# A change to a kernel

A Trainium2 kernel in raw Bass. Each change is traced through the code before it is run; then its result is given, and at the end why.

## The inputs

From the reference program:

~~~python
D_MODEL = 1024
BATCH = 1
SEQ = 512
DEPTH = 2
CHUNK = 64
EPS = 1e-6
ROPE_THETA = 10000.0
MASK_VALUE = -1e30
A_HEADS = 8
A_KV_HEADS = 2
A_HEAD_DIM = 64
A_WIDTH = A_HEADS * A_HEAD_DIM
A_KV_WIDTH = A_KV_HEADS * A_HEAD_DIM
WINDOW = 128
WINDOW_CHUNKS = WINDOW // CHUNK
B_GROUPS = 8
B_GROUP_DIM = 64
B_WIDTH = B_GROUPS * B_GROUP_DIM
B_BLOCK = 128
C_HEADS = 4
C_KEY_DIM = 128
C_VAL_DIM = 128
C_WIDTH = C_HEADS * C_KEY_DIM
N_BRANCH = 3
BRANCH_WIDTH = 512
IN_SIZES = (A_WIDTH, A_KV_WIDTH, A_KV_WIDTH, A_WIDTH,
            B_WIDTH, B_WIDTH, B_WIDTH,
            C_WIDTH, C_WIDTH, C_WIDTH, C_WIDTH,
            N_BRANCH * D_MODEL)
IN_WIDTH = sum(IN_SIZES)
SPLIT_IDX = tuple(int(i) for i in np.cumsum(IN_SIZES)[:-1])
kernel_name = "hybrid_swa_gmlp_hgrn2_block"
_drawn_inputs = setup_inputs
def setup_inputs(seed: int = 0) -> dict:
    key = jax.random.key(seed)
    ks = jax.random.split(key, 16)
    f32 = jnp.float32
    x = jax.random.normal(ks[0], (BATCH, SEQ, D_MODEL), f32)
    offsets = jax.random.randint(ks[1], (BATCH, 1), 0, 1024, dtype=jnp.int32)
    positions = (offsets + jnp.arange(SEQ, dtype=jnp.int32)[None, :]).astype(jnp.int32)
    w_in = jax.random.normal(ks[2], (DEPTH, D_MODEL, IN_WIDTH), f32) * D_MODEL ** -0.5
    b_merge = jax.random.normal(ks[3], (DEPTH, N_BRANCH, D_MODEL), f32) * 0.1
    w_branch = jax.random.normal(ks[4], (DEPTH, N_BRANCH, BRANCH_WIDTH, D_MODEL), f32) * BRANCH_WIDTH ** -0.5
    w_out = jax.random.normal(ks[5], (DEPTH, D_MODEL, D_MODEL), f32) * (0.5 * D_MODEL ** -0.5)
    norm_g = 1.0 + 0.05 * jax.random.normal(ks[6], (DEPTH, D_MODEL), f32)
    final_g = 1.0 + 0.05 * jax.random.normal(ks[7], (D_MODEL,), f32)
    attn_sinks = 0.5 * jax.random.normal(ks[8], (DEPTH, A_HEADS), f32)
    sp_w = jax.random.normal(ks[9], (DEPTH, B_GROUPS, B_BLOCK, B_BLOCK), f32) * (0.5 * B_BLOCK ** -0.5)
    sp_b = 1.0 + 0.1 * jax.random.normal(ks[10], (DEPTH, B_GROUPS, B_BLOCK), f32)
    sp_ln_g = 1.0 + 0.05 * jax.random.normal(ks[11], (DEPTH, B_WIDTH), f32)
    sp_ln_b = 0.05 * jax.random.normal(ks[12], (DEPTH, B_WIDTH), f32)
    hgrn_lb = jax.random.normal(ks[13], (DEPTH, C_WIDTH), f32)
    hgrn_norm_g = 1.0 + 0.05 * jax.random.normal(ks[14], (DEPTH, C_WIDTH), f32)
    return {"x": x, "positions": positions, "w_in": w_in, "b_merge": b_merge,
            "w_branch": w_branch, "w_out": w_out, "norm_g": norm_g, "final_g": final_g,
            "attn_sinks": attn_sinks, "sp_w": sp_w, "sp_b": sp_b, "sp_ln_g": sp_ln_g,
            "sp_ln_b": sp_ln_b, "hgrn_lb": hgrn_lb, "hgrn_norm_g": hgrn_norm_g}
def setup_inputs(seed=0):
    import zlib
    import numpy as np
    out = dict(_drawn_inputs(seed))
    spreads = {}
    factors = {'b_merge': 5.188,
     'attn_sinks': 62.35,
     'sp_b': 3.819,
     'sp_ln_g': 21.896,
     'sp_ln_b': 22.33,
     'hgrn_norm_g': 5.009}
    for name, (base, spread) in spreads.items():
        noise = np.random.default_rng([zlib.crc32(name.encode()), seed]).standard_normal(out[name].shape)
        drawn = base * np.exp(spread * noise) if base else spread * noise
        out[name] = __import__('jax').numpy.asarray(drawn.astype(out[name].dtype))
    for name, factor in factors.items():
        out[name] = (out[name] * factor).astype(out[name].dtype)
    return out
~~~

## The kernel

This version passes the check below. Parts that the changes do not touch are left out, as marked.

~~~python
from contextlib import ExitStack
import numpy as np
import concourse.bass as bass
from concourse import mybir
DEPTH, T, D = 2, 512, 1024
P = 128
KT = D // P
TB = T // P
A_HEADS, HD = 8, 64
EPS = 1e-6
ROPE_THETA = 10000.0
MASK_VALUE = -1e30
AQ, AK, AV, AG, BU, BV, BG, CQ, CF, CI, CG, MG = (
    int(v) for v in np.cumsum([0, 512, 128, 128, 512, 512, 512, 512, 512, 512, 512, 512]))
UC = 256
KB = 1024
UNITS = ([("kv", 0), ("q", 0), ("q", 1)]
         + [(k, p) for p in range(2) for k in ("cf", "cq", "ci")]
         + [("bv", 0), ("bv", 1), ("ag", 0), ("ag", 1), ("bu", 0), ("bu", 1)]
         + [("bg", 0), ("bg", 1), ("cg", 0), ("cg", 1)]
         + [(k, i - (k == "mix")) for i in range(13) for k in ("merge", "mix") if 0 <= i - (k == "mix") < 12]
         + [("out", o) for o in range(4)])
NU = len(UNITS)
JOBS = [(u, t) for u in range(NU) for t in range(2)]
NJ = len(JOBS)
KIND = ["kv"[t] if UNITS[u][0] == "kv" else UNITS[u][0] for u, t in JOBS]
FIRST = {UNITS[u]: n for n, (u, t) in enumerate(JOBS) if t == 0}
K_JOB, V_JOB = FIRST[("kv", 0)], FIRST[("kv", 0)] + 1
ROPE_JOBS = [n for n in range(NJ) if KIND[n] in ("k", "q")]
JOBS_TO = [max(n for n, (v, _) in enumerate(JOBS) if v == u) + 1 for u in range(NU)]
BY_VECTOR = ("cf", "cq", "ag", "bu", "bg", "cg", "merge", "mix", "out")
EVAC_NO = []
for _k in KIND:
    _e = "v" if _k in BY_VECTOR else "a"
    EVAC_NO.append((_e, 1 + sum(e == _e for e, _ in EVAC_NO)))
SG_JOBS = [n for n in range(NJ) if KIND[n] in ("ag", "bu", "bg", "cg")]
GATE_JOBS = [n for n in SG_JOBS if KIND[n] != "bu"]
BRANCH = {"ag": 0, "bg": 1, "cg": 2}
# ... lines 39 to 45 stand in the diff
ROPE_FIRST = (3, 3, 4, 4, 5)
LAST_OUT = 2 * NU - 4
X_BACK = 44
NJP = 3
WB, RB = 2, 3
def constants():
    c = np.zeros((P, P + MASKS + 8), np.float32)
# ... lines 53 to 65 stand in the diff
    c[:, o] = np.tile(freq, P // (HD // 2))
    c[:, o + 1] = np.where(np.arange(P) % HD < HD // 2, -2.0, 2.0)
    return c
def build(nc, x, positions, w_in, b_merge, w_branch, w_out, norm_g, final_g, attn_sinks, sp_w, sp_b,
          sp_ln_g, sp_ln_b, hgrn_lb, hgrn_norm_g, consts, out):
    f32, f32r, i32 = mybir.dt.float32, mybir.dt.float32r, mybir.dt.int32
    ALU = mybir.AluOpType
    ACT = mybir.ActivationFunctionType
    AX = mybir.AxisListType.X
    SCALE = HD ** -0.5
    NC_ = consts.shape[1]
    ctx = ExitStack()
    with ctx:
        base = [-(-nc.sbuf_base // 32) * 32]
        def region(kib):
            at = base[0]
            base[0] += int(kib * KB)
            return at
        def at(name, shape, offset, dt=f32):
            return nc.alloc_sbuf_tensor_at(name, shape, dt, offset=offset)
        XT = at("xT", [P, KT, T], region(16))
        HH = at("h_hi", [P, KT, T], r_hh := region(16), f32r)
        HL = at("h_lo", [P, KT, T], region(16), f32r)
        r_raw = region(8 * RB)
        RAW = at("w_raw", [P, RB, KT * UC], r_raw)
        WLO = at("w_lo", [P, RB, KT * UC], r_raw, f32r)
        WHI = at("w_hi", [P, WB, KT * UC], region(8 * WB), f32r)
        r_brh, r_brl = region(24), region(24)
        BRH = at("branch_hi", [P, 3, 4, T], r_brh, f32r)
        BRL = at("branch_lo", [P, 3, 4, T], r_brl, f32r)
        OX = at("branch_out", [P, 3, 4, T], r_brh)
        r_ob, r_oc3 = r_brh + 8 * KB, r_brh + 22 * KB
        SPW = at("sp_w_rows", [P, 8, P], r_ob)
        LNG = at("ln_g", [P, T], r_ob + 4 * KB)
        LNB = at("ln_b", [P, T], r_ob + 6 * KB)
        SPB = at("sp_b_rows", [P, 4, P], r_oc3)
        PR = at("probs", [P, 2, TB, P], r_brl)
        VF = at("v_a_features", [P, T], r_brl)
        VA = at("v_a", [P, TB, P], r_brl + 4 * KB)
        KP = at("k_rot", [P, T], r_brl + 6 * KB)
        BC = [at(f"decay_cum{p}", [P, 2, T], r_brl + (8 + 8 * p) * KB) for p in range(2)]
        KK = [at(f"key_c{p}", [P, 2, T], r_brl + (12 + 8 * p) * KB) for p in range(2)]
        r_scr = region(40)
        YH = at("y_hi", [P, KT, T], r_scr, f32r)
        YL = at("y_lo", [P, KT, T], r_scr + 16 * KB, f32r)
        GM = at("merge_gate", [P, 2, 2, T], r_scr + 32 * KB)
        XTOK = at("x_tokens", [P, TB, D], r_scr)
# ... lines 113 to 127 left out
        AT = at("attnT", [P, 2, T], r_at)
        R1 = at("rope_cos", [P, T], r_at)
        R2 = at("rope_sin", [P, T], r_at + 2 * KB)
        TP = at("product", [P, 2, T], r_at)
        ST = at("state", [P, 2, 3, P], region(3))
        r_sg = region(4)
        SG = at("gate", [P, 2, T], r_sg)
        QR = at("q_raw", [P, 3, T], r_sg)
        HK = [at(f"key_blocks{p}", [P, 2 * T], r) for p, r in enumerate((r_brh + 16 * KB, r_brl + 8 * KB))]
        HQ = [at(f"query_blocks{p}", [P, 2 * T], r) for p, r in enumerate((r_sg, r_scr + 12 * KB))]
        TT = at("full", [P, 2, T], r_tt := region(4))
        KS = at("k_groups_swapped", [P, T], r_tt + 2 * KB)
        CST = at("consts", [P, NC_], region(NC_ * 4 / KB))
        ONE = at("ones", [P, P], region(0.5))
        RS = at("rstd", [P, T], region(2))
        COS = at("cos", [P, T], r_cos := region(2))
        SIN = at("sin", [P, T], region(2))
        base[0] = -(-base[0] // 32) * 32
        small = at("small", [P, 312], region(1248 / KB))
        assert DEPTH == 2
        assert base[0] <= nc.sbuf_usable_end, (base[0], nc.sbuf_usable_end)
        VL = small[:, 0:96].rearrange("p (l c) -> p l c", l=2)
        SK, NSK = small[:, 152:160], small[:, 160:168]
        MX, NM, SM, ES, DN, RD = (small[:, 168 + 8 * c:176 + 8 * c].rearrange("p (h t) -> p h t", h=2)
                                  for c in range(6))
        BS = small[:, 216:240].rearrange("p (b s) -> p b s", b=4)
        MV = small[:, 240:248].rearrange("p (b s) -> p b s", b=4)
        RL = small[:, 248:252]
        EP = small[:, 252:253]
        PIH = small[:, 253:254]
        RT = small[:, 254:258]
        XS = small[:, 258:306].rearrange("p (b h s) -> p b h s", b=TB, h=2)
        MS = small[:, 306:310]
        VR = at("vec_rows", [64, P], r_brl + 12 * KB)
        VN = at("norm_rows", [16, P], r_brl + 12 * KB + KB // 2)
        LBT = at("lb_work", [P, 64], r_brl + 13 * KB)
        DG = at("rstd_diagonal", [P, TB, P], r_tt)
        POSI = at("pos_int", [P, T], r_brh, i32)
        ANG = at("angle", [P, T], r_brh + 2 * KB)
        TRN = at("turns", [P, T], r_brh + 4 * KB)
        SH = at("sin_half", [P, T], r_brh + 6 * KB)
        CH = at("cos_half", [P, T], r_brh + 8 * KB)
        WOH = [at(f"w_out_hi{h}", [P, KT, T], r, f32r) for h, r in enumerate((r_hh, r_brh + 8 * KB))]
        WOL = [at(f"w_out_lo{h}", [P, KT, T], r, f32r) for h, r in enumerate((r_hh + 16 * KB, r_brl))]
        OUTL = at("out_low", [P, TB, T], r_scr + 32 * KB)
        OUTH = at("out_high", [P, TB, T], r_raw)
        FGB = at("final_g_rows", [P, D], r_cos)
        SQD = at("squares", [P, T], r_sg)
# ... lines 176 to 183 stand in the diff
        PJ = [ctx.enter_context(nc.psum_tensor(f"pj{b}", [P, T], f32)) for b in range(NJP)]
        M = [ctx.enter_context(nc.psum_tensor(f"mx{b}", [P, T], f32)) for b in range(5)]
        def sem(name):
            return ctx.enter_context(nc.semaphore(name))
        PER_LAYER = dict(
            side_in=16 * 6, pj_done=NJ, act_evac=sum(e == "a" for e, _ in EVAC_NO),
            vec_evac=sum(e == "v" for e, _ in EVAC_NO), norm_sum=1, rstd_ready=1, vT_done=1, va_ready=1, clamped=2,
            vb_ready=1, sg_ready=len(SG_JOBS), gm_ready=24, rope_done=5, k_swapped=1, scores_done=4, negmax_ready=4,
            exp_done=4, probs_ready=4, pT_done=4, pT_evac=4, pv_done=4, oa_evac=4, first_zero=1, sig_ready=2,
            logf_ready=2, c_keys=2, diff_done=2 * LEVELS + 4, decay_ready=2 * LEVELS + 4, ops_ready=2 * LEVELS + 2,
            lev_done=2 * LEVELS + 2, at_evac=2 * LEVELS + 2, khat_ready=2, khT_done=2, khT_evac=2, upd_done=2,
            state_ready=2, oc_done=2, oc_evac=2, ocn_done=2, oc_rstd=2, oc_ready=2, wT_done=1, wT_evac=1, wT_ready=1,
            ln_stats=1, ln_rstd=1, ln_scaled=1, gv_ready=1, sv_done=4, gated=len(SG_JOBS), br_hi=len(GATE_JOBS),
            br_lo=len(GATE_JOBS), y_full=KT, y_hi=KT, y_lo=KT, pool_step=1)
        per_layer = {}
        def lsem(name):
            s = sem(name)
            per_layer[s.num] = PER_LAYER[name]
            return s
        def counted(layer):
            return lambda s, v: layer * per_layer[s.num] + v
        raw_in = [sem(f"raw_in{b}") for b in range(RB)]
        rawx_in = [sem(f"rawx_in{o}") for o in range(2)]
        w_hi, w_lo, w_lo_vec = sem("w_hi"), sem("w_lo"), sem("w_lo_vec")
        vec_step, act_step = sem("vec_step"), sem("act_step")
        side_in = lsem("side_in")
        pj_done = lsem("pj_done")
        act_evac, vec_evac = lsem("act_evac"), lsem("vec_evac")
        norm_sum, rstd_ready = lsem("norm_sum"), lsem("rstd_ready")
        vT_done, va_ready = lsem("vT_done"), lsem("va_ready")
        clamped, vb_ready, sg_ready, gm_ready = (
            lsem(n) for n in ("clamped", "vb_ready", "sg_ready", "gm_ready"))
        pool_step = lsem("pool_step")
        rope_done, k_swapped = lsem("rope_done"), lsem("k_swapped")
        scores_done, negmax_ready, exp_done = lsem("scores_done"), lsem("negmax_ready"), lsem("exp_done")
        probs_ready, pT_done, pT_evac, pv_done = lsem("probs_ready"), lsem("pT_done"), lsem("pT_evac"), lsem("pv_done")
        oa_evac, first_zero = lsem("oa_evac"), lsem("first_zero")
        sig_ready, logf_ready = lsem("sig_ready"), lsem("logf_ready")
        c_keys = lsem("c_keys")
        diff_done, decay_ready, ops_ready = lsem("diff_done"), lsem("decay_ready"), lsem("ops_ready")
        lev_done, at_evac = lsem("lev_done"), lsem("at_evac")
        khat_ready, khT_done, khT_evac = lsem("khat_ready"), lsem("khT_done"), lsem("khT_evac")
        upd_done, state_ready, oc_done = lsem("upd_done"), lsem("state_ready"), lsem("oc_done")
        oc_evac, ocn_done, oc_rstd, oc_ready = lsem("oc_evac"), lsem("ocn_done"), lsem("oc_rstd"), lsem("oc_ready")
        wT_done, wT_evac, wT_ready = lsem("wT_done"), lsem("wT_evac"), lsem("wT_ready")
        ln_stats, ln_rstd, ln_scaled, gv_ready = lsem("ln_stats"), lsem("ln_rstd"), lsem("ln_scaled"), lsem("gv_ready")
# ... lines 230 to 250 left out
        def level_ops(p, lev):
            return HK[p] if lev == LEVELS - 1 else XL[lev % 2]
# ... lines 253 to 270 left out
        def unit_load(v):
# ... lines 272 to 276 left out
            if kind == "mix":
                p, n = divmod(i, 3)
                rows = w_branch[layer, n, :, p * UC:(p + 1) * UC]
                return (buf[:, 0:4, :], rows.rearrange("(k p) c -> p k c", p=P))
# ... lines 281 to 289 left out
        def rows_of(v, half):
            kn = 4 if UNITS[v % NU][0] == "mix" else KT
            return slice(half * kn // 2, (half + 1) * kn // 2), slice(0, UC)
# ... lines 293 to 324 left out
        def _(sp):
            def load_x(j):
                c = slice(2 * j * P, 2 * (j + 1) * P)
                sp.dma_start(XTOK[:, :, c], x[0, :, c].rearrange("(b p) d -> p b d", p=P)).then_inc(x_in[j], 16)
            buf, src = unit_load(0)
            sp.dma_start(CST[:, :], consts[:, :]).then_inc(cst_in, 16)
            load_x(0)
            sp.dma_start(buf[:, 0:2, :], src[:, 0:2, :]).then_inc(first_in[0], 16)
            load_x(1)
            sp.dma_start(buf[:, 2:4, :], src[:, 2:4, :]).then_inc(first_in[1], 16)
            load_x(2)
            sp.dma_start(buf[:, 4:8, :], src[:, 4:8, :]).then_inc(raw_in[0], 16)
# ... lines 337 to 365 left out
            for tb in range(TB):
                rows = slice(tb * P, (tb + 1) * P)
                sp.wait_ge(o_low, tb + 1)
                sp.dma_start(out[0, rows, 0:T], OUTL[:, tb, :]).then_inc(out_sent, 16)
                sp.wait_ge(o_high, tb + 1)
                sp.dma_start(out[0, rows, T:D], OUTH[:, tb, :]).then_inc(out_sent, 16)
            sp.wait_ge(out_sent, 16 * 2 * TB)
        @block.tensor
        def _(pe):
# ... lines 375 to 390 left out
            pe.transpose(M[1][:, 0:16], VN[0:16, :], CST[0:16, 0:16]).then_inc(normT_done, 1)
# ... lines 392 to 395 left out
            pe.transpose(PJ[2][:, 0:64], VR[0:64, :], CST[0:64, 0:64]).then_inc(vecT_done, 1)
# ... lines 397 to 399 left out
            def program(layer):
# ... lines 401 to 420 left out
                def three(bank, wh, wl, ah, al, first, final):
                    pe.matmul(bank, wh, ah, start=first, stop=False)
                    pe.matmul(bank, wh, al, start=False, stop=False)
                    return pe.matmul(bank, wl, ah, start=False, stop=final)
                def project_both(n, layer):
                    claim(n, layer)
                    claim(n + 1, layer)
                    for k in range(KT):
# ... lines 429 to 442 left out
                        for t in range(2):
                            bank, wh, wl, ah, al, kn = operands(n + t)
                            c = slice(t * P, (t + 1) * P)
                            last = three(bank[:, :], wh[:, k, c], wl[:, k, c], ah[:, k, :], al[:, k, :],
# ... lines 447 to 449 left out
                def project(n, layer):
# ... lines 451 to 453 left out
                    bank, wh, wl, ah, al, kn = operands(n)
                    if kind in ("ci", "bv"):
                        for b in range(2):
                            tok = slice((2 * t + b) * P, (2 * t + b + 1) * P)
                            for k in range(KT):
                                last = three(bank[:, b * UC:(b + 1) * UC], ah[:, k, tok], al[:, k, tok],
# ... lines 460 to 464 left out
                    c = slice(t * P, (t + 1) * P)
                    for k in range(kn):
                        last = three(bank[:, :], wh[:, k, c], wl[:, k, c], ah[:, k, :], al[:, k, :],
                                     k == 0, k == kn - 1)
                    last.then_inc(pj_done, 1)
                def transpose_values():
                    evacuated(pe, V_JOB, layer)
                    for tb in range(TB):
                        last = pe.transpose(M[2][:, tb * P:(tb + 1) * P], VF[:, tb * P:(tb + 1) * P], ID)
                    last.then_inc(vT_done, 1)
                def scores(j):
                    if j == 0:
                        pe.wait_ge(rope_done, upto(rope_done, 5))
                        pe.wait_ge(k_swapped, upto(k_swapped, 1))
                    else:
                        pe.wait_ge(pT_evac, upto(pT_evac, j))
                    for tb in range(TB):
                        q0 = tb * P
                        parts = [(slice(64, P), slice(q0, q0 + P), slice(q0 + 64, q0 + P), slice(q0, q0 + P)),
                                 (slice(0, 64), slice(q0, q0 + 64), slice(q0, q0 + 64), slice(q0, q0 + 64))]
                        if tb > 0:
                            parts.append((slice(0, 64), slice(q0 + 64, q0 + P), slice(q0, q0 + 64), slice(q0 - 64, q0)))
                        for rows, cols, queries, held in parts:
                            for half in range(2):
                                d = slice(half * HD, (half + 1) * HD)
                                keys = KP if j // 2 == half else KS
                                last = pe.matmul(M[half][rows, cols], QP[d, j, queries], keys[d, held],
                                                 start=True, stop=True)
                    last.then_inc(scores_done, 1)
                def transpose_probs(j):
                    pe.wait_ge(probs_ready, upto(probs_ready, j + 1))
                    for half in range(2):
                        for tb in range(TB):
                            last = pe.transpose(M[half][:, tb * P:(tb + 1) * P], PR[:, half, tb, :], ID)
                    last.then_inc(pT_done, 1)
                def attend(j):
                    pe.wait_ge(pT_evac, upto(pT_evac, j + 1))
                    if j == 0:
                        pe.wait_ge(first_zero, upto(first_zero, 1))
                        pe.wait_ge(vb_ready, upto(vb_ready, 1))
                    else:
                        pe.wait_ge(oa_evac, upto(oa_evac, j))
                    v = slice(j // 2 * HD, (j // 2 + 1) * HD)
                    for tb in range(TB):
                        for values, q0 in ((VB, tb * P), (VA, tb * P + 64)):
                            for half in range(2):
                                o = slice(half * HD, (half + 1) * HD)
                                last = pe.matmul(M[2][o, q0:q0 + 64], values[:, tb, v], PT[:, half, q0:q0 + 64],
                                                 start=True, stop=True)
                    last.then_inc(pv_done, 1)
                def diagonal(p):
                    pe.wait_ge(ops_ready, upto(ops_ready, (LEVELS + 1) * p + 1))
# ... lines 517 to 526 stand in the diff
                    s = 64 >> lev
                    pe.wait_ge(ops_ready, upto(ops_ready, (LEVELS + 1) * p + lev + 2))
                    ops = level_ops(p, lev)
                    bank = level_bank(lev)
                    if lev == 0:
                        for hb in range(2 * TB):
                            low, up = (ops[:, hb * P + u * 64:hb * P + u * 64 + 64] for u in range(2))
                            rows = slice(hb % 2 * 64, hb % 2 * 64 + 64)
                            last = pe.matmul(bank[rows, hb // 2 * 64:hb // 2 * 64 + 64], low, up, start=True, stop=True)
                        last.then_inc(lev_done, 1)
# ... lines 537 to 547 stand in the diff
                    pe.wait_ge(khat_ready, upto(khat_ready, p + 1))
                    pe.wait_ge(at_evac, upto(at_evac, (LEVELS + 1) * (p + 1)))
                    for hh in range(2):
                        for c in range(3):
                            last = pe.transpose(M[3 + hh][:, c * P:(c + 1) * P], KK[p][:, hh, c * P:(c + 1) * P], ID)
                    last.then_inc(khT_done, 1)
                def state_updates(p):
                    pe.wait_ge(khT_evac, upto(khT_evac, p + 1))
                    evacuated(pe, FIRST[("ci", p)] + 1, layer)
                    for hh in range(2):
                        h = 2 * p + hh
                        for c in range(3):
                            last = pe.matmul(M[3 + hh][:, c * P:(c + 1) * P], KHT[:, hh, c, :],
                                             VC[:, c, h * P:(h + 1) * P], start=True, stop=True)
                    last.then_inc(upd_done, 1)
                def recurrent_out(p):
                    pe.wait_ge(state_ready, upto(state_ready, p + 1))
                    for hh in range(2):
                        h = 2 * p + hh
                        for tb in range(TB):
                            b = slice(tb * P, (tb + 1) * P)
                            last = pe.matmul(M[3 + hh][:, b], VC[:, tb, h * P:(h + 1) * P], AT[:, hh, b],
                                             start=True, stop=(tb == 0))
                            if tb > 0:
                                last = pe.matmul(M[3 + hh][:, b], ST[:, hh, tb - 1, :], QC[p][:, hh, b],
                                                 start=False, stop=True)
                    last.then_inc(oc_done, 1)
                def head_norm(p):
                    pe.wait_ge(oc_evac, upto(oc_evac, p + 1))
                    for hh in range(2):
                        last = pe.matmul(M[3 + hh][:, :], ONE[:, :], AT[:, hh, :], start=True, stop=True)
                    last.then_inc(ocn_done, 1)
                def transpose_spatial():
                    pe.wait_ge(side_in, upto(side_in, 16 * 6))
                    pe.wait_ge(pT_evac, upto(pT_evac, A_HEADS // 2))
                    for g in range(8):
                        last = pe.transpose(M[g // 4][:, (g % 4) * P:(g % 4 + 1) * P], SPW[:, g, :], ID)
                    last.then_inc(wT_done, 1)
                def spatial(ct):
                    if ct == 0:
                        pe.wait_ge(wT_ready, upto(wT_ready, 1))
                        pe.wait_ge(gv_ready, upto(gv_ready, 1))
                        pe.wait_ge(oa_evac, upto(oa_evac, 4))
                    if ct == 3:
                        pe.wait_ge(gated, upto(gated, SG_JOBS.index(FIRST[("bu", 0)]) + 1))
                    bank = M[ct % 3]
                    for nb in range(TB):
                        for g in range(2):
                            c = (2 * ct + g) * HD
                            last = pe.matmul(bank[g * HD:(g + 1) * HD, nb * P:(nb + 1) * P], GV[:, nb, c:c + HD],
# ... lines 598 to 629 left out
                def out_tokens():
                    for j in range(2 * TB):
                        half, tb = divmod(j, TB)
                        rows = slice(tb * P, (tb + 1) * P)
# ... lines 634 to 638 left out
                        def add_y(j, k):
                            rows = slice(j % TB * P, (j % TB + 1) * P)
                            last = three(out_bank(j)[:, :], YH[:, k, rows], YL[:, k, rows], WOH[j // TB][:, k, :],
# ... lines 642 to 682 left out
        def _(act):
# ... lines 684 to 715 left out
            def quarter(q):
                act.wait_ge(first_in[q], 16)
                k = slice(2 * q, 2 * q + 2)
# ... lines 719 to 742 left out
            def rsqrt(dst, src, scale):
                chained(act.activation(dst, src, ACT.Ln, bias=EP, scale=scale))
                return act.activation(dst, dst, ACT.Exp, scale=-0.5)
            def program(layer):
                upto = counted(layer)
                bm, hng, lb, oml, noml = vectors(layer)
                def evac(n):
# ... lines 750 to 752 left out
                    src = bank_of(n)[:, :]
# ... lines 754 to 757 left out
                    if kind in ("q", "k"):
# ... lines 759 to 761 left out
                        for a in range(0, P, HD):
                            b, c = a + HD // 2, a + HD
                            act.activation(QS[a:b, r % 3, :], src[b:c], ACT.Copy)
                            act.activation(QS[b:c, r % 3, :], src[a:b], ACT.Copy)
                        act.activation(QR[:, r % 3, :], src, ACT.Copy).then_inc(done, 1)
                    elif kind == "v":
                        act.activation(VF[:, :], src, ACT.Copy).then_inc(done, 1)
                    else:
# ... lines 770 to 772 left out
                        for b in range(2):
                            tb = 2 * t + b
                            last = act.activation(dst[:, tb, i * UC:(i + 1) * UC], src[:, b * UC:(b + 1) * UC], fn,
# ... lines 776 to 830 left out
                def block4_exp(p):
                    act.wait_ge(diff_done, upto(diff_done, (LEVELS + 2) * p + 1))
                    act.activation(E[1][:, :], E[0][:, :], ACT.Exp, scale=0.5)
                    act.activation(E[0][:, :], E[0][:, :], ACT.Exp, scale=-0.5).then_inc(decay_ready, 1)
                def decay_exp(p, lev):
                    act.wait_ge(diff_done, upto(diff_done, (LEVELS + 2) * p + lev + 2))
                    act.activation(E[lev % 2][:, :], E[lev % 2][:, :], ACT.Exp).then_inc(decay_ready, 1)
                def block_exp(p):
                    act.wait_ge(diff_done, upto(diff_done, (LEVELS + 2) * (p + 1)))
                    act.wait_ge(ops_ready, upto(ops_ready, (LEVELS + 1) * (p + 1)))
# ... lines 841 to 851 left out
                def recurrent_evac(p):
                    act.wait_ge(oc_done, upto(oc_done, p + 1))
                    for hh in range(2):
                        act.activation(OX[:, 2, 2 * p + hh, :], M[3 + hh][:, :], ACT.Copy)
                        last = act.activation(AT[:, hh, :], M[3 + hh][:, :], ACT.Square)
                    last.then_inc(oc_evac, 1)
                def head_rstd(p):
                    act.wait_ge(ocn_done, upto(ocn_done, p + 1))
                    for hh in range(2):
                        last = act.activation(AT[:, hh, :], M[3 + hh][:, :], ACT.Ln, bias=EP, scale=1.0 / P)
                    chained(last)
                    act.activation(AT[:, :, :], AT[:, :, :], ACT.Exp, scale=-0.5).then_inc(oc_rstd, 1)
# ... lines 864 to 945 left out
                for p, d in enumerate(DIAG):
                    phase[FIRST[("cf", p)] + 2].append((forget, p))
                    phase[d - 2].append((block4_exp, p))
                    for lev in range(LEVELS):
                        phase[d + (-1, -1, 0, 0, 3)[lev]].append((decay_exp, p, lev))
                    phase[d + LEVELS].append((block_exp, p))
# ... lines 952 to 990 left out
        def _(pool):
# ... lines 992 to 1000 left out
            def program(layer):
                upto = counted(layer)
                def ln_affine():
                    pool.wait_ge(side_in, upto(side_in, 16 * 6))
                    pool.wait_ge(ln_scaled, upto(ln_scaled, 1))
                    pool.tensor_tensor(out=GV[:, :, :], in0=GV[:, :, :], op=ALU.mult,
                                       in1=LNG[:, :].unsqueeze(1).to_broadcast([P, TB, T])).then_inc(pool_step, 1)
                    pool.wait_ge(pool_step, upto(pool_step, 1))
                    pool.tensor_tensor(out=GV[:, :, :], in0=GV[:, :, :], op=ALU.add,
                                       in1=LNB[:, :].unsqueeze(1).to_broadcast([P, TB, T])).then_inc(gv_ready, 1)
                def branch_lo(n):
# ... lines 1012 to 1015 left out
                    if kind == "bg" and ct == 0:
                        pool.wait_ge(oc_done, upto(oc_done, 1))
                        pool.wait_ge(lev_done, upto(lev_done, 2 * (LEVELS + 1)))
# ... lines 1019 to 1043 left out
        def _(dve):
# ... lines 1045 to 1087 left out
            def quarter(q):
                dve.wait_ge(w_hi if q else quarter_hi, 1)
                k = slice(2 * q, 2 * q + 2)
# ... lines 1091 to 1144 left out
            def rstd_diagonal():
# ... lines 1146 to 1148 left out
                dve.tensor_tensor(out=DG[:, :, :], in0=ID.unsqueeze(1).to_broadcast([P, TB, P]),
                                  in1=RT.unsqueeze(2).to_broadcast([P, TB, P]), op=ALU.mult).then_inc(p_diag, 1)
# ... lines 1151 to 1164 left out
            def program(layer):
                upto = counted(layer)
                bm, hng, lb, oml, noml = vectors(layer)
                def evac(n):
# ... lines 1169 to 1172 left out
                    src = bank_of(n)[:, :]
                    dve.wait_ge(pj_done, upto(pj_done, n + 1))
                    if kind in ("cf", "cq"):
                        dst = (BC if kind == "cf" else QC)[i]
                        dve.tensor_tensor(out=dst[:, t, :], in0=src, in1=RS[:, :], op=ALU.mult).then_inc(vec_evac, 1)
                    elif n in SG_JOBS:
# ... lines 1179 to 1183 left out
                        dve.tensor_tensor(out=SG[:, s % 2, :], in0=src, in1=RS[:, :], op=ALU.mult).then_inc(vec_evac, 1)
                    elif kind == "merge":
                        if i >= 2:
                            evacuated(dve, FIRST[("mix", i - 2)] + t, layer)
                        dve.tensor_tensor(out=GM[:, i % 2, t, :], in0=src, in1=RS[:, :], op=ALU.mult)\
                           .then_inc(vec_evac, 1)
                    elif kind == "mix":
                        p, b = divmod(i, 3)
                        dve.wait_ge(gm_ready, upto(gm_ready, 2 * i + t + 1))
                        if b == 0:
# ... lines 1194 to 1198 left out
                            dve.tensor_tensor(out=TT[:, t, :], in0=src, in1=GM[:, i % 2, t, :], op=ALU.mult)\
                               .then_inc(vec_evac, 1)
                            return
                        dve.tensor_tensor(out=TP[:, t, :], in0=src, in1=GM[:, i % 2, t, :], op=ALU.mult)\
# ... lines 1203 to 1209 left out
                    else:
                        m = 2 * i + t
                        dve.tensor_tensor(out=XT[:, m, :], in0=src, in1=XT[:, m, :], op=ALU.add).then_inc(vec_evac, 1)
# ... lines 1213 to 1246 left out
                def normalise(j):
# ... lines 1248 to 1252 left out
                    dve.tensor_tensor(out=PR[:, :, :, :].rearrange("p h b k -> p (h b) k"),
                                      in0=PR[:, :, :, :].rearrange("p h b k -> p (h b) k"),
                                      in1=RD.rearrange("p h t -> p (h t)").unsqueeze(2).to_broadcast([P, 2 * TB, P]),
# ... lines 1256 to 1270 left out
                    dve.wait_ge(c_keys, upto(c_keys, p + 1))
                def halves(a, s):
                    return a.rearrange("p (b u s) -> p b u s", u=2, s=s)
                def block4_diffs(p):
                    if p == 0:
                        dve.wait_ge(rope_done, upto(rope_done, 5))
                    else:
                        dve.wait_ge(state_ready, upto(state_ready, 1))
                    b = BC[p][:, :, :].rearrange("p h t -> p (h t)").rearrange("p (b u) -> p b u", u=4)
                    mid2 = E[1][:, 0:2 * T // 4]
                    chained(dve.tensor_tensor(out=mid2, in0=b[:, :, 1], in1=b[:, :, 2], op=ALU.add))
                    dve.scalar_tensor_tensor(out=E[0][:, :].rearrange("p (b u) -> p b u", u=4), in0=b, scalar=2.0,
                                             in1=mid2.unsqueeze(2).to_broadcast([P, 2 * T // 4, 4]),
                                             op0=ALU.mult, op1=ALU.subtract).then_inc(diff_done, 1)
                def block4_operands(p):
                    dve.wait_ge(decay_ready, upto(decay_ready, (LEVELS + 2) * p + 1))
                    if p == 1:
                        dve.wait_ge(oc_done, upto(oc_done, 1))
                    dve.tensor_tensor(out=HK[p][:, :], in0=KK[p][:, :, :].rearrange("p h t -> p (h t)"),
                                      in1=E[0][:, :], op=ALU.mult)
                    evacuated(dve, FIRST[("cq", p)] + 1, layer)
                    dve.tensor_tensor(out=HQ[p][:, :], in0=QC[p][:, :, :].rearrange("p h t -> p (h t)"),
                                      in1=E[1][:, :], op=ALU.mult).then_inc(ops_ready, 1)
                def diffs(p, lev):
                    s = 64 >> lev
                    b = halves(BC[p][:, :, :].rearrange("p h t -> p (h t)"), s)
                    e = halves(E[lev % 2][:, :], s)
                    dve.wait_ge(ops_ready, upto(ops_ready, (LEVELS + 1) * p + max(lev, 1)))
                    mid = b[:, :, 0, s - 1:s].to_broadcast([P, 1024 // (2 * s), s])
                    dve.tensor_tensor(out=e[:, :, 0, :], in0=mid, in1=b[:, :, 0, :], op=ALU.subtract)
                    dve.tensor_tensor(out=e[:, :, 1, :], in0=b[:, :, 1, :], in1=mid, op=ALU.subtract).then_inc(diff_done, 1)
                def operands(p, lev):
                    s = 64 >> lev
                    dve.wait_ge(decay_ready, upto(decay_ready, (LEVELS + 2) * p + lev + 2))
                    back = (0, 0, 2, 3, 1)[lev]
                    if p + back > 0:
                        dve.wait_ge(lev_done, upto(lev_done, (LEVELS + 1) * p + back))
                    e, o = halves(E[lev % 2][:, :], s), halves(level_ops(p, lev)[:, :], s)
                    k, q = (halves(a[p][:, :, :].rearrange("p h t -> p (h t)"), s) for a in (KK, QC))
                    dve.tensor_tensor(out=o[:, :, 0, :], in0=k[:, :, 0, :], in1=e[:, :, 0, :], op=ALU.mult)
                    dve.tensor_tensor(out=o[:, :, 1, :], in0=q[:, :, 1, :], in1=e[:, :, 1, :], op=ALU.mult)\
                       .then_inc(ops_ready, 1)
                def take_block4(p):
                    dve.wait_ge(lev_done, upto(lev_done, (LEVELS + 1) * p + 1))
                    if p == 0:
                        dve.wait_ge(rope_done, upto(rope_done, 5))
                    else:
# ... lines 1318 to 1328 stand in the diff
                    dve.wait_ge(lev_done, upto(lev_done, (LEVELS + 1) * p + (3, 3, 5, 5, 6)[lev]))
                    dve.wait_ge(at_evac, upto(at_evac, (LEVELS + 1) * p + lev + 1))
                    src = level_bank(lev)
                    if lev == 0:
                        at5 = AT[:, :, :].rearrange("p h (c v t) -> p (h c) v t", v=2, t=P)
                        for v in range(2):
                            last = dve.tensor_copy(at5[0:64, :, v, 64:128],
# ... lines 1336 to 1349 stand in the diff
                    dve.wait_ge(ops_ready, upto(ops_ready, (LEVELS + 1) * (p + 1) - 1))
                    for hh in range(2):
                        last = dve.tensor_tensor(out=E[1][:, hh * 3 * P:(hh + 1) * 3 * P].rearrange("p (c t) -> p c t", t=P),
                                                 in0=b[:, hh, 0:3, P - 1:P].to_broadcast([P, 3, P]),
                                                 in1=b[:, hh, 0:3, :], op=ALU.subtract)
                    last.then_inc(diff_done, 1)
                def decayed(p):
                    dve.wait_ge(decay_ready, upto(decay_ready, (LEVELS + 2) * (p + 1)))
                    dve.wait_ge(ops_ready, upto(ops_ready, (LEVELS + 1) * (p + 1)))
                    for hh in range(2):
                        dve.tensor_tensor(out=KK[p][:, hh, 0:3 * P], in0=KK[p][:, hh, 0:3 * P],
                                          in1=E[1][:, hh * 3 * P:(hh + 1) * 3 * P], op=ALU.mult)
                    dve.tensor_tensor(out=QC[p][:, :, :].rearrange("p h t -> p (h t)"),
                                      in0=QC[p][:, :, :].rearrange("p h t -> p (h t)"), in1=E[0][:, :], op=ALU.mult)\
                       .then_inc(khat_ready, 1)
                def states(p):
                    dve.wait_ge(upd_done, upto(upd_done, p + 1))
                    if p == 1:
                        dve.wait_ge(oc_done, upto(oc_done, 1))
                    for hh in range(2):
                        chained(dve.tensor_copy(ST[:, hh, 0, :], M[3 + hh][:, 0:P]))
                    for c in (1, 2):
                        for hh in range(2):
                            eb = E[0][:, hh * T + (c + 1) * P - 1:hh * T + (c + 1) * P]
                            last = dve.scalar_tensor_tensor(out=ST[:, hh, c, :], in0=ST[:, hh, c - 1, :], scalar=eb,
                                                            in1=M[3 + hh][:, c * P:(c + 1) * P],
                                                            op0=ALU.mult, op1=ALU.add)
                            if (c, hh) != (2, 1):
                                chained(last)
                    last.then_inc(state_ready, 1)
                def head_scaled(p):
                    dve.wait_ge(oc_rstd, upto(oc_rstd, p + 1))
                    for hh in range(2):
                        h = 2 * p + hh
                        last = dve.scalar_tensor_tensor(out=OX[:, 2, h, :], in0=OX[:, 2, h, :], scalar=hng[:, h:h + 1],
                                                        in1=AT[:, hh, :], op0=ALU.mult, op1=ALU.mult)
                    last.then_inc(oc_ready, 1)
                def spatial_mask():
                    dve.wait_ge(wT_evac, upto(wT_evac, 1))
                    dve.memset(WT[64:128, :, 0:64], 0.0).then_inc(wT_ready, 1)
                def layer_norm_stats():
                    evacuated(dve, FIRST[("bv", 1)] + 1, layer)
                    for tb in range(TB):
                        last = dve.bn_stats(BS[:, tb, :], GV[:, tb, :])
                    chained(last)
                    for tb in range(TB):
                        last = dve.bn_aggr(MV[:, tb, :], BS[:, tb, :])
# ... lines 1397 to 1403 left out
                def gate_product(n):
# ... lines 1405 to 1407 left out
                    if kind == "bu":
                        dve.wait_ge(sv_done, upto(sv_done, ct + 1))
                        chained(dve.tensor_tensor(out=OX[:, 1, ct, :].rearrange("p (n t) -> p n t", t=P),
                                                  in0=M[ct % 3][:, :].rearrange("p (n t) -> p n t", t=P),
                                                  in1=SPB[:, ct, :].unsqueeze(1).to_broadcast([P, TB, P]), op=ALU.add))
# ... lines 1413 to 1549 left out
~~~

## The check

Each version is built for the chip and then run in the instruction-level simulator with its race detector on. The run must end, and the outputs must be finite and agree with the reference within bounds. A version can fail by a data race, a semaphore race, a deadlock, NaN or inf, wrong values, a read of memory that it has not written, or a refusal by the build. The simulator fills memory that was never written with NaN and refuses most reads of bytes that still belong to an earlier tile.

## Change 1, to the kernel above

~~~diff
--- before.py
+++ after.py
@@ -39,7 +39,7 @@
 LEVELS = 5
 DIAG = (12, 26)
 LATE = (9, 7)
-MASKS = 16 + 8 * (LEVELS - 1)
+MASKS = 8 + 4 * (LEVELS - 2)
 VISITS = ((0, 1), (2, 3, 4))
 ATTN = 7
 ROPE_AT = (2, 3, 4, 5, 6)
@@ -53,13 +53,13 @@
     masks = c[:, P:P + MASKS].view(np.uint8)
     c[:, 0:P] = np.eye(P)
     for i in range(P):
-        for t in range(i % 64, i % 64 // 4 * 4 + 4):
+        for t in range(i % 32, i % 32 // 4 * 4 + 4):
             masks[i, t] = 1
-    for lev in range(1, LEVELS):
+    for lev in range(2, LEVELS):
         s = 64 >> lev
         for i in range(P):
             if i % (2 * s) < s:
-                b = i % 64 // (2 * s) + 32 // s * (lev + 1)
+                b = i % 32 // (2 * s) + 16 // s * lev
                 masks[i, b * s:(b + 1) * s] = 1
     o = P + MASKS
     freq = np.float32(ROPE_THETA) ** (-np.arange(0, HD, 2, dtype=np.float32) / np.float32(HD))
@@ -176,8 +176,8 @@
         ID = CST[:, 0:P]
         FREQ, SIGN2 = (CST[:, P + MASKS + c:P + MASKS + c + 1] for c in (0, 1))
         def mask(lev):
-            return CST[:, P + 8 * (lev + 1):P + 8 * (lev + 2)].bitcast(mybir.dt.uint8)
-        MASK4 = CST[:, P:P + 16].bitcast(mybir.dt.uint8)
+            return CST[:, P + 4 * lev:P + 4 * (lev + 1)].bitcast(mybir.dt.uint8)
+        MASK4 = CST[:, P:P + 8].bitcast(mybir.dt.uint8)
         def vectors(layer):
             return (VL[:, layer, 8:32], *(VL[:, layer, c:c + 4] for c in (32, 36, 40, 44)))
         SQL, SQH, SQB, RO = (small[:, c:c + 4] for c in (96, 100, 104, 108))
@@ -517,10 +517,9 @@
                     if p == 1:
                         pe.wait_ge(oc_rstd, upto(oc_rstd, 1))
                     for hb in range(2 * TB):
-                        for half in range(2):
-                            rows = slice(half * 64, half * 64 + 64)
-                            b = slice(hb * P + half * 64, hb * P + half * 64 + 64)
-                            last = pe.matmul(M[4][rows, hb * 64:(hb + 1) * 64], HK[p][:, b], HQ[p][:, b],
+                        for g in range(4):
+                            b = slice(hb * P + g * 32, hb * P + (g + 1) * 32)
+                            last = pe.matmul(M[4][g * 32:(g + 1) * 32, hb * 32:(hb + 1) * 32], HK[p][:, b], HQ[p][:, b],
                                              start=True, stop=True)
                     last.then_inc(lev_done, 1)
                 def level(p, lev):
@@ -537,11 +536,21 @@
                         return
                     if lev >= 2:
                         pe.wait_ge(at_evac, upto(at_evac, (LEVELS + 1) * p + (3 if lev == 4 else 1)))
+                    if lev == 1:
+                        for hb in range(2 * TB):
+                            for half in range(2):
+                                g = hb % 2 * 2 + half
+                                low, up = (ops[:, hb * P + half * 64 + u * 32:hb * P + half * 64 + u * 32 + 32]
+                                           for u in range(2))
+                                last = pe.matmul(bank[g * 32:(g + 1) * 32, hb // 2 * 32:hb // 2 * 32 + 32], low, up,
+                                                 start=True, stop=True)
+                        last.then_inc(lev_done, 1)
+                        return
                     for hb in range(2 * TB):
-                        for half in range(2):
-                            blk = ops[:, hb * P + half * 64:hb * P + half * 64 + 64]
+                        for g in range(4):
+                            blk = ops[:, hb * P + g * 32:hb * P + (g + 1) * 32]
                             upper = blk.rearrange("p (b u s) -> p b u s", u=2, s=s)[:, :, 1, :]
-                            last = pe.matmul(bank[half * 64:half * 64 + 64, hb * 32:(hb + 1) * 32], blk, upper,
+                            last = pe.matmul(bank[g * 32:(g + 1) * 32, hb * 16:(hb + 1) * 16], blk, upper,
                                              start=True, stop=True)
                     last.then_inc(lev_done, 1)
                 def transpose_khat(p):
@@ -1318,11 +1327,11 @@
                         dve.wait_ge(oc_ready, upto(oc_ready, 1))
                     at4 = AT[:, :, :].rearrange("p h (b t) -> p (h b) t", t=P)
                     chained(dve.memset(AT[:, :, :], 0.0))
-                    for half in range(2):
-                        rows = slice(half * 64, half * 64 + 64)
-                        last = dve.copy_predicated(at4[rows, :, half * 64:half * 64 + 64],
-                                                   MASK4[rows, :].unsqueeze(1).to_broadcast([64, 2 * TB, 64]),
-                                                   M[4][rows, :].rearrange("p (b t) -> p b t", t=64))
+                    for g in range(4):
+                        rows = slice(g * 32, (g + 1) * 32)
+                        last = dve.copy_predicated(at4[rows, :, g * 32:(g + 1) * 32],
+                                                   MASK4[rows, :].unsqueeze(1).to_broadcast([32, 2 * TB, 32]),
+                                                   M[4][rows, 0:T // 2].rearrange("p (b t) -> p b t", t=32))
                     last.then_inc(at_evac, 1)
                 def take_level(p, lev):
                     s = 64 >> lev
@@ -1336,14 +1345,24 @@
                                                    src[v * 64:v * 64 + 64, 0:4 * 64].rearrange("p (c t) -> p c t", t=64))
                         last.then_inc(at_evac, 1)
                         return
-                    nb = 32 // s
-                    at6 = AT[:, :, :].rearrange("p h (c v b u s) -> p (h c) v b u s", v=2, u=2, s=s, b=nb)
-                    for half in range(2):
-                        rows = slice(half * 64, half * 64 + 64)
+                    if lev == 1:
+                        at5 = AT[:, :, :].rearrange("p h (c v t) -> p (h c) v t", v=2, t=P)
+                        for v in range(2):
+                            for half in range(2):
+                                g = v * 2 + half
+                                last = dve.tensor_copy(at5[half * 64:half * 64 + 32, :, v, half * 64 + 32:half * 64 + 64],
+                                                       src[g * 32:(g + 1) * 32, 0:4 * 32]
+                                                       .rearrange("p (c t) -> p c t", t=32))
+                        last.then_inc(at_evac, 1)
+                        return
+                    nb = 16 // s
+                    at6 = AT[:, :, :].rearrange("p h (c g b u s) -> p (h c) g b u s", g=4, u=2, s=s, b=nb)
+                    for g in range(4):
+                        rows = slice(g * 32, (g + 1) * 32)
                         msk = mask(lev)[rows, :].rearrange("p (b s) -> p b s", s=s).unsqueeze(1)\
-                                                .to_broadcast([64, 2 * TB, nb, s])
-                        last = dve.copy_predicated(at6[rows, :, half, :, 1, :], msk,
-                                                   src[rows, 0:2 * TB * 32].rearrange("p (c b s) -> p c b s", b=nb, s=s))
+                                                .to_broadcast([32, 2 * TB, nb, s])
+                        last = dve.copy_predicated(at6[rows, :, g, :, 1, :], msk,
+                                                   src[rows, 0:2 * TB * 16].rearrange("p (c b s) -> p c b s", b=nb, s=s))
                     last.then_inc(at_evac, 1)
                 def block_diffs(p):
                     b = BC[p][:, :, :].rearrange("p h (c t) -> p h c t", t=P)
~~~

### Trace

1. The hunks in order.
 - `MASKS` goes from 16+8·4 = 48 to 8+4·3 = 20 floats, which narrows `consts`, `CST` and `NC_`.
 - `constants()` rebuilds the block-4 mask on 32 columns and the level masks for levels 2 to 4 only.
 - `mask(lev)` and `MASK4` take new `CST` slices.
 - `diagonal` writes `M[4]` as four 32-partition tiles, columns 0 to 255.
 - `level` gains a branch for `lev == 1`, and the general branch becomes four 32-row groups with 16 columns per block.
 - `take_block4` makes four predicated copies instead of two.
 - `take_level` gains four plain copies for level 1 and four predicated copies for levels 2 to 4.
 - No wait or increment target changes.

2. Do the mask bytes match their readers? `masks` is 20·4 = 80 bytes wide.
 - `MASK4` is `P:P + 8`, bytes 0 to 31. Row 37 gives i%32 = 5, so t runs from 5 to 7. Row 127 gives 31, so t is 31. Both fit.
 - `mask(lev)` covers bytes 16·lev to 16·lev+15.
 - Level 2 has s=16 and `16 // s * lev` = 2, so bytes 32 to 47.
 - Level 3 has s=8 and b starts at 6, so byte 48, with b up to 7 ending at 63.
 - Level 4 has s=4 and b from 16 to 19, bytes 64 to 79.
 - The last byte is exactly the end. `o = P + MASKS` and `FREQ, SIGN2` move together through `MASKS`, so the frequencies are not overwritten.

3. Who asks for `mask(1)`, which now names bytes 16 to 31 of `MASK4`? Level 0 returns early as before, and level 1 returns in its new branch before `msk = mask(lev)[rows, :]`. No printed line reads it.

4. Does the smaller `CST` upset the addresses? `NC_` = 128+20+8 = 156, or 624 bytes, against 736 before. 624 is 19.5·32, so `ONE`, `RS`, `COS` and `SIN` now start 16 bytes past a 32-byte multiple. They are fp32, and the Trainium skill's SBUF page asks only for a start at a multiple of the element size. `small` is rounded up to 32 again by `base[0] = -(-base[0] // 32) * 32`. The total shrinks. What `alloc_sbuf_tensor_at` itself demands is not printed; nothing shown rejects a multiple of 16.

5. `diagonal`, first trip hb=0, g=0: keys `HK[p][:, 0:32]`, queries the same columns of `HQ`, output `M[4][0:32, 0:32]`. Middle trip hb=3, g=2: b = 448:480, output rows 64:96, columns 96:128. Last trip hb=7, g=3: b = 992:1024, rows 96:128, columns 224:256. Each output is 32 keys by 32 queries, and eight hb values fill 256 columns on every quadrant.

6. Is an output at partition 96 legal? The former code started at 0 and 64. The Trainium skill's TensorE page lets the column tile follow the output's start partition at 0/32/64/96, with M=32 filling one strip. The contraction is the full 128 rows, so every matmul shares one row tile, and the warning about different row tiles in one bank does not arise. Whether the builder adds a stricter test for 96 is not printed.

7. Could `start=True` on one tile harm another? It clears written-bits for the bank in the written quadrant, not data. Every matmul here is a complete group with `start=True, stop=True`, so nothing still accumulates when bits are cleared.

8. `take_block4` reads `M[4][rows, 0:T // 2]` as (b=8, t=32), which is what step 5 wrote, no more. Destination `at4[rows, :, g * 32:(g + 1) * 32]` has shape [32, 8, 32], and the mask broadcast matches. Group g=3, row 97, t=2: key 97, query 98, same 4-block, causal. Entries outside the 4-blocks may be large but are not predicated; the memset before is `chained`. Is the instruction legal? Output, mask and data all start on partition g·32, and of the two inputs only the mask is in SBUF, so the different-quadrant hang for two SBUF inputs has no pair to act on.

9. Level 1 on PE: hb=0, half=1 gives g=1, `low` = columns 64:96, `up` = 96:128, output rows 32:64, columns 0:32. Middle trip hb=3, half=0 gives g=2, `low` = 384:416, rows 64:96, columns 32:64. Last trip hb=7, half=1 gives g=3, `low` = 960:992, `up` = 992:1024, rows 96:128, columns 96:128. Each (g, hb//2) pair is distinct, and 128 columns on all quadrants are filled. One `lev_done` increment comes before the return, so the count per level is still one.

10. Level 1 on VectorE: `at5` splits (c=2, v=2, t=128), so (h c) is hb//2 and v is hb%2. For v=1, half=0, source rows are 64:96 and the destination is partitions 0:32, columns 32:64 of odd blocks. The matmul for hb=3, half=0 placed its result there at column group 1. Does dropping the mask admit non-causal entries? Keys lie at half·64 to +31 and queries at half·64+32 to +63, so every entry is causal. The partition shift has quadrant starts on both sides, and there is one SBUF-free input. `at_evac` rises once.

11. Levels 2 to 4 on PE: `blk` has 32 columns, and `upper` is (nb, s) with nb·s = 16. Level 2 gives 1·16, level 3 gives 2·8, level 4 gives 4·4. Last trip: hb=7, g=3, rows 96:128, columns 112:128. At level 2 the rearrange (b u s) has 2s = 32, exactly one group. Level 1 would not divide 32 by 64, but it returned before.

12. The matching reads use `src[rows, 0:2 * TB * 16]`, columns 0 to 127, as (c=8, b, s). `at6` has 4·nb·2·s = 128 per block, hence c=4 per h and eight in all. Take level 3, g=2, key row 64+18: i%32 = 18, 18%16 = 2 < 8, mask b=1. Destination columns are 64 + 1·16 + 8 to +15, that is 88 to 95. Key 82 lies in pair 80 to 95, whose upper half is 88 to 95. Correct. Stale PSUM or NaN cannot enter, as all 32 rows by 128 columns are written.

13. Together do the levels still cover the triangle? The 4-block diagonal, pairs with s=4, 8, 16, the 32-pairs of level 1 and the 64-pair of level 0 tile it without overlap.

14. Do the waits still guard the banks? `level_bank` is left out. The new writes use fewer columns from column 0 of the same `bank` than the old 256, on the same partitions, so they stay inside any region it names. `take_level` still waits `lev_done` for (3, 3, 5, 5, 6), and PE still waits `at_evac` before level 2 and above. PE matmuls complete in program order by the Trainium skill, so the increment on the last of the longer loops covers them all. VectorE runs in order, and the increment sits on the last copy of disjoint partition or column ranges, with an `at_evac` wait before the next level.

15. Weighing. Masks, shapes, coverage and counters agree. The riskiest new access is the output tile at partition 96, closed by `M[4][g * 32:(g + 1) * 32, ...]` with M=32 at a legal column position; the remaining doubt is an unseen builder limit on 96 or on the 16-byte offsets. The forecast is a pass.

Verdict before the run: it passes the check (chance of passing: 83 in 100).

### Result

The version was refused by the build.

~~~text
AssertionError: SBUF tensor ones_105 offset=220912 not aligned to 32
  line 1567, in kernel: build(nc, out=o, **args)
  line 141, in build: ONE = at("ones", [P, P], region(0.5))
  line 85, in at: return nc.alloc_sbuf_tensor_at(name, shape, dt, offset=offset)
~~~

## Trying a fix

The build refuses `ONE`, tensor `ones_105`, because offset 220912 is not a multiple of 32. Step 4 derived the odd 16 bytes but let them stand. `MASKS` at 20 makes `NC_` 128+20+8 = 156, so `region(NC_ * 4 / KB)` reserves 624 bytes after `CST` at 220288 and `ONE` lands 16 bytes past a multiple of 32. The old 48 gave 736 bytes, 23 times 32. The changed `MASKS` line set it off. `RS`, `COS` and `SIN` would inherit the same shift; the other printed regions are multiples of 32. A repair must reserve a multiple of 32 bytes for `CST`. Rounding its region does so for every mask width and leaves the table's layout and the input's width alone, whereas padding `MASKS` would add unused columns.

~~~diff
--- before.py
+++ after.py
@@ -138,5 +138,5 @@
         TT = at("full", [P, 2, T], r_tt := region(4))
         KS = at("k_groups_swapped", [P, T], r_tt + 2 * KB)
-        CST = at("consts", [P, NC_], region(NC_ * 4 / KB))
+        CST = at("consts", [P, NC_], region(-(-NC_ // 8) * 32 / KB))
         ONE = at("ones", [P, P], region(0.5))
         RS = at("rstd", [P, T], region(2))
~~~

`-(-156 // 8) * 32` is 640, so `ONE` starts at 220928, which is 6904 times 32, and the 512 and 2048 byte regions after it keep the alignment. The total still lies 96 bytes below the passing version's. `CST` keeps 156 columns, so its load and slices are unchanged. The refusal came before any instruction was built, so an objection to output partition 96 or to a new access pattern could still appear; the traced shapes and waits make that unlikely. Chance of passing: 86 in 100.

The patched version passed the check.

The run confirms that the build accepts the rounded region and that the rest of change 1 passes, though the patched version was not run on a chip. The patch cures the misaligned start, adds no wait and gives up only 16 bytes of padding. The cause's "A repair must reserve a multiple of 32 bytes for `CST`" is too strict: rounding `base[0]` just before `ONE` would align it too.

## Why change 1 failed

The rule that decides the case comes from the build's message: `alloc_sbuf_tensor_at` wants a 32-byte multiple as its offset, which is stricter than the element-size rule for operands. The code's rounding of `base[0]` before `small` comes too late for `ONE`, `RS`, `COS` and `SIN`. Before the change, the wider mask table happened to fill whole 32-byte units, and that width alone protected these lines.

On a chip. The build refuses this version, so no program exists and nothing reaches a chip.

The trace in hindsight. Step 4 went wrong. It found the 16-byte shift, then answered it with the skill's element-size rule and "nothing shown rejects a multiple of 16". It took operand legality for the allocator's rule, though it admitted that the allocator's demand was not printed.

The printed code pointed the other way. `base = [-(-nc.sbuf_base // 32) * 32]` rounds the start to 32, the cursor is rounded to 32 again before `small`, and every printed `region` size other than those of `CST` and `small` is a multiple of 512 bytes. Of the regions printed before `small`, `CST` alone could upset the cursor, and only its size changed. Step 4 read the second rounding as a comfort.

Step 15 kept the 16-byte offsets as a doubt but ranked the tile at partition 96 above them; the patched version passed with that tile in place. The counts of masks, tiles and columns in steps 2 and 5 to 12 hold.

To carry over. When a change resizes a buffer placed by a running offset, recompute the start of each buffer after it up to the next rounding, and hold it to the multiple to which the code itself rounds, not only to the element size.
